# A change to a kernel

A Trainium2 kernel in Tile for eight cores. Each change is traced through the code before it is run; then its result is given, and at the end why.

## The inputs

From the reference program:

~~~python
D_MODEL = 1024
BATCH = 1
SEQ = 256
DEPTH = 1
DEC_BATCH = 1
DEC_SEQ = 2048
PAST_LEN = 128
D_MIX = D_MODEL
N_MIXERS = 4
D_BRANCH = D_MIX // N_MIXERS
N_GROUPS = 4
D_GROUP = D_BRANCH // N_GROUPS
POOL_WINDOWS = (2, 4, 8, 16)
CHUNK = 128
GRID_W = 64
NA_KH_MAX = 8
NA_KW = 16
N_IN_SLICES = 11
D_IN = N_IN_SLICES * D_BRANCH
RMS_EPS = 1e-6
LN_EPS = 1e-5
kernel_name = "hybrid_parallel_group_encoder"
_first_inputs = setup_float32
_narrow_inputs = setup_float32
_drawn_inputs = setup_float32
def setup_float32(seed: int = 0) -> dict:
    key = jax.random.key(0)
    ks = jax.random.split(key, 17)
    f32 = jnp.float32
    n = lambda k, s: jax.random.normal(k, s, f32)
    return {
        "x_prompt": n(ks[0], (BATCH, SEQ, D_MODEL)),
        "x_sample": n(ks[1], (DEC_BATCH, DEC_SEQ, D_MODEL)),
        "c_prompt": n(ks[2], (BATCH, D_MODEL)),
        "c_sample": n(ks[3], (DEC_BATCH, D_MODEL)),
        "norm_g": 1.0 + 0.02 * n(ks[4], (DEPTH, D_MODEL)),
        "w_ada": n(ks[5], (DEPTH, D_MODEL, 3 * D_MODEL)) * (0.5 * D_MODEL ** -0.5),
        "b_ada": 0.02 * n(ks[6], (DEPTH, 3 * D_MODEL)),
        "w_in": n(ks[7], (DEPTH, D_MODEL, D_IN)) * D_MODEL ** -0.5,
        "w_out": n(ks[8], (DEPTH, D_MIX, D_MODEL)) * D_MIX ** -0.5,
        "pool_w": n(ks[9], (DEPTH, N_GROUPS, D_GROUP, D_GROUP)) * D_GROUP ** -0.5,
        "pool_scale": 1.0 + 0.02 * n(ks[10], (DEPTH, D_BRANCH)),
        "sgu_norm_g": 1.0 + 0.02 * n(ks[11], (DEPTH, D_BRANCH)),
        "sgu_w": n(ks[12], (DEPTH, N_GROUPS, CHUNK, CHUNK)) * CHUNK ** -0.5,
        "sgu_b": 1.0 + 0.02 * n(ks[13], (DEPTH, N_GROUPS, CHUNK)),
        "fnet_w": n(ks[14], (DEPTH, N_GROUPS, D_GROUP, D_GROUP)) * D_GROUP ** -0.5,
        "na_rpb": 0.1 * n(ks[15], (DEPTH, N_GROUPS, 2 * NA_KH_MAX - 1, 2 * NA_KW - 1)),
        "final_norm_g": 1.0 + 0.02 * n(ks[16], (D_MODEL,)),
    }
def setup_float32(seed=0):
    import zlib
    import numpy as np
    out = dict(_first_inputs(seed))
    spreads = {}
    factors = {'norm_g': 8.0,
     'b_ada': 4.513,
     'pool_scale': 8.0,
     'sgu_norm_g': 8.0,
     'sgu_b': 8.0,
     'na_rpb': 8.0,
     'final_norm_g': 2.864}
    for name, (base, spread) in spreads.items():
        noise = np.random.default_rng([zlib.crc32(name.encode()), seed]).standard_normal(out[name].shape)
        drawn = base * np.exp(spread * noise) if base else spread * noise
        out[name] = __import__('jax').numpy.asarray(drawn.astype(out[name].dtype))
    for name, factor in factors.items():
        out[name] = (out[name] * factor).astype(out[name].dtype)
    return out
def setup_float32(seed=0):
    out = dict(_narrow_inputs(seed))
    wider = {'pool_scale': 4.62,
     'sgu_norm_g': 6.08,
     'sgu_b': 6.27,
     'na_rpb': 7.51,
     'final_norm_g': 3.37}
    for name, times in wider.items():
        mean = out[name].mean()
        out[name] = (mean + times * (out[name] - mean)).astype(out[name].dtype)
    return out
def setup_float32(seed=0):
    import zlib
    import numpy as np
    out = dict(_drawn_inputs(seed))
    spreads = {}
    factors = {}
    for name, (base, spread) in spreads.items():
        noise = np.random.default_rng([zlib.crc32(name.encode()), seed]).standard_normal(out[name].shape)
        drawn = base * np.exp(spread * noise) if base else spread * noise
        out[name] = __import__('jax').numpy.asarray(drawn.astype(out[name].dtype))
    for name, factor in factors.items():
        out[name] = (out[name] * factor).astype(out[name].dtype)
    return out
def setup_inputs():
    return {k: jnp.asarray(v).astype(jnp.bfloat16) for k, v in setup_float32(0).items()}
~~~

## The kernel

This version passes the check below. Parts that the changes do not touch are left out, as marked.

~~~python
import numpy as np
import ml_dtypes
from concourse import mybir
import concourse.bass as bass
from concourse.libnrt import PhysicalAddress, get_dma_mask_from_physical, logical_to_physical_core_id
BF = mybir.dt.bfloat16
F32 = mybir.dt.float32
AF = mybir.ActivationFunctionType
ALU = mybir.AluOpType
AX = ("core_a", "core_b", "hbm")
G8 = [list(range(8))]
NEG = -1.0e30
# ... lines 13 to 16 left out
def _tables():
# ... lines 18 to 23 left out
    ct = np.zeros((8, 128, 8, 2, 256))
# ... lines 25 to 30 left out
    pt = np.zeros((8, 128, 2, 2, 32))
# ... lines 32 to 58 left out
    for half in range(2):
        cc = 32 * half + 31 - np.arange(32)
# ... lines 61 to 64 left out
        cm[:, half] = np.tile(mm[:, (0 if half == 0 else 24):(40 if half == 0 else 64)], (4, 1))
# ... lines 66 to 73 left out
def kernel(tc, ins, outs):
    nc = tc.nc
    T = {k: nc.inline_tensor(v, name="tab_" + k) for k, v in _tables().items()}
    pid = nc.partition_id()
    POOLE = [mybir.EngineType.Pool]
    def popc(m):
        return bin(m).count("1")
    def phys(arm, rank):
        base = arm.logical - arm.logical % 8
        return PhysicalAddress.from_phys(
            logical_to_physical_core_id(base + rank, arm.pa.node_id, trn_type="TRN2"), arm.pa.node_id)
    def send(cc, arm, d, dst, src, sem, local=None):
        t = phys(arm, d)
        m = get_dma_mask_from_physical(arm.pa.phys, t.phys)
        cc.remote_dma(dst, src, remote_sem=sem, pid=t.pnc, routing_id=t.rid, dma_engine_mask=m, local_sem=local)
        return popc(m)
# ... lines 90 to 94 left out
    es = contextlib.ExitStack()
    with es:
        es.enter_context(tc.manual_schedule())
        sb = es.enter_context(tc.sbuf_pool(name="sb", bufs=1))
        wk = es.enter_context(tc.sbuf_pool(name="wk", bufs=2))
        ps = es.enter_context(tc.psum_pool(name="ps", bufs=8))
        def S(name, shape, dt=BF):
            return sb.tile(shape, dt, name=name)
        def P(shape, dt=F32, name="pb"):
            return ps.tile(shape, dt, name=name, tag="bank")
        xe = S("xe", [128, 2, 8, 256])
        wada = xe[:].rearrange("p a b c -> p (a b c)")[:, 0:3072].rearrange("p (k c) -> p k c", k=8)
        cvec = S("cvec", [128, 2, 8])
        xt = S("xt", [128, 3, 1024])
        bada = S("bada", [1, 384])
        wsrc = ins["w_ada"][0].rearrange("(p k) c -> p k c", k=8)
        nc.scalar.dma_start(out=cvec[:, 0, :], in_=ins["c_sample"][0].rearrange("(p k) -> p k", k=8))
# ... lines 112 to 136 stand in the diff
        zz = S("zz", [1, 128])
        nc.vector.memset(zz[:], 0.0)
        nc.gpsimd.dma_start(out=scr[0:1, 64:1924], in_=ins["na_rpb"].rearrange("o h a b -> o (h a b)"))
        pad = scr[0:1, 0:1]
        nc.gpsimd.dma_start(out=bass.AP(tensor=pad.tensor, offset=pad.offset, ap=[[2048, 1], [1924, 2], [1, 64]]), in_=zz[0:1, :].rearrange("o (a b) -> o a b", a=2))
        blob = S("blob", [128, 1076])
        nc.sync.dma_start(out=blob[:], in_=T["blob"][bass.ds(pid, 1)].rearrange("o p c -> (o p) c"))
# ... lines 144 to 151 left out
        for h in range(4):
            src = scr[0:1, 0:1]
            src = bass.AP(tensor=src.tensor, offset=src.offset + 64 - 24 + 465 * h, ap=[[1, 32], [31, 15], [1, 48]])
            nc.sync.dma_start(out=rtab[32 * h:32 * h + 32], in_=src)
        mhalf = S("mhalf", [128, 1], F32)
        nc.vector.memset(mhalf[:], -0.5)
        ones = S("ones", [1, 2])
# ... lines 159 to 164 stand in the diff
        nc.vector.memset(qbd[:], 0.0)
        pbias = S("pbias", [128, 4, 64])
        nc.vector.memset(pbias[:], NEG)
        pbufs = []
        for i in range(4):
# ... lines 170 to 180 stand in the diff
                nc.tensor.matmul(mps[:, t, :], wada[:, k, t * 128:(t + 1) * 128], csil[:, :, k], start=(k == 0), stop=False)
            nc.tensor.matmul(mps[:, t, :], bada[0:1, t * 128:(t + 1) * 128], ones[:], start=False, stop=True)
        mod_s = S("mod_s", [128, 3, 2], F32)
        junk = S("junk", [128, 1024])
        junk2 = S("junk2", [128, 1024])
        ssq = S("ssq", [128, 3], F32)
# ... lines 187 to 199 stand in the diff
        vE = S("vE", [128, 6, 256])
        kT = [S("kT%d" % ct, [128, 12, 64]) for ct in range(2)]
        landkp = S("landkp", [128, 8, 64])
        landpp = S("landpp", [128, 2, 768])
        kp = S("kp", [128, 2, 32])
        gx = S("gx", [128, 2, 256])
        pp = S("pp", [32, 3, 256])
        halo = [ap for tl in (kT[0], kT[1]) for ap in (tl[:, 0:4, :], tl[:, 8:12, :])] + [vE[:, 0:2, :], vE[:, 4:6, :]]
# ... lines 208 to 224 left out
        def plan_p(r):
            return [((r + j) % 8, landpp[32 * (r % 4):32 * (r % 4) + 32, r // 4, :], pp[:].rearrange("p a b -> p (a b)")) for j in range(8)]
        ces = es.enter_context(contextlib.ExitStack())
        coll = ces.enter_context(tc.collective(replica_groups=G8, shared_outs=[modl[:], landx[:], landkp[:], landpp[:]] + halo, sems=5))
        def exchange(plan, sem, acq):
            for arm in tc.SwitchCoreId(POOLE, n=128):
                r = arm.logical % 8
                sent[arm.logical] = sent.get(arm.logical, 0) + sum(send(coll, arm, d, dst, src, sem, coll.sems[4]) for d, dst, src in plan(r))
                coll.wait_inc(sem, expect(arm, plan), acquire=acq)
        sent = {}
        exchange(plan_m, coll.sems[0], [modl[:]])
        modv = modl[:].rearrange("p r (t i) -> p (r t) i", i=2)
        tpA = [P([128, 4, 256], BF), P([128, 4, 256], BF)]
        tpB = P([128, 8, 64], BF)
        for t in range(3):
            n = NTOK[t]
            nc.vector.tensor_scalar(out=xn[0:n, t], in0=xt[0:n, t], scalar1=rstd[0:n, t:t + 1], scalar2=None, op0=ALU.mult)
        for t in range(3):
            n = NTOK[t]
            for k in range(8):
                dst = tpA[k // 4][:, k % 4, t * 128:(t + 1) * 128] if t < 2 else tpB[:, k, :]
                nc.tensor.transpose(dst, xn[0:n, t, k * 128:(k + 1) * 128], ident[0:n, 0:n])
        cps = P([128, 16], BF)
# ... lines 248 to 264 stand in the diff
        for lo, hi, idx in ((256, 304, 1), (304, 320, 0)):
# ... lines 266 to 271 stand in the diff
        for a in range(4):
            nc.gpsimd.tensor_copy(out=bias[:, a], in_=btab[:, :, 3:11, :])
        nc.gpsimd.tensor_copy(out=pbias[:, :, bass.ds((pid % 2) * 24, 40)], in_=btab[:, bass.ds(pid % 2, 1), bass.ds(7 - pid // 2, 4), :].rearrange("p o r c -> p (o r) c"))
        def proj_ch(s, ct, n=288):
            p_ = P([128, 512])
            for k in range(8):
                nc.tensor.matmul(p_[:, 0:n], win[s][:, k, ct * 128:(ct + 1) * 128], hT[:, k, 0:n], start=(k == 0), stop=(k == 7))
            return p_
        def proj_tok(s, t):
            p_ = P([128, 512])
            for k in range(8):
                nc.tensor.matmul(p_[:, 0:256], hT[:, k, t * 128:t * 128 + 128], win[s][:, k, :], start=(k == 0), stop=(k == 7))
            return p_
        prm = P([128, 3, 2, 32])
        def proj_prm(i, s):
# ... lines 287 to 303 stand in the diff
        for a in range(4):
            for lo, hi, d0, c0 in ((0, 4 - a, 11, 0), (8 - a, 8, 3 - a, 2)):
                if hi <= lo:
                    continue
                v = bias[:, a, :, lo:hi, :]
                nc.vector.tensor_scalar(out=v, in0=v, scalar1=sel[:, c0 + 1:c0 + 2], scalar2=None, op0=ALU.mult)
                for half in range(2):
                    nc.vector.scalar_tensor_tensor(out=bias[:, a, half, lo:hi, :], in0=btab[:, half, d0:d0 + hi - lo, :], scalar=sel[:, c0:c0 + 1], in1=bias[:, a, half, lo:hi, :], op0=ALU.mult, op1=ALU.add)
        for t in range(2):
            p_ = proj_tok(C_IN, t)
            nc.scalar.copy(out=gx[:, t, :], in_=p_[:, 0:256])
# ... lines 315 to 320 stand in the diff
            nc.scalar.activation(out=gv[:, t], in_=p_[:, 0:256], func=AF.Gelu_apprx_tanh)
        proj_prm(2, B_V)
        load_win(D_G)
        for which, nm in ((0, "pool_w"), (1, "fnet_w")):
            for h in range(2):
                nc.sync.dma_start(out=bdw[64 * h:64 * h + 64, which, :, 64 * h:64 * h + 64],
                                  in_=ins[nm][0].rearrange("(ct h) c d -> h c ct d", h=2)[h])
        bB = S("bB", [128, 2, 128])
        for h in range(4):
            nc.sync.dma_start(out=bB[64 * (h % 2):64 * (h % 2) + 64, h // 2, :], in_=ins["sgu_b"][0, h:h + 1, :].broadcast_to([64, 128]))
        prs = S("prs", [128, 3, 2, 32])
        nc.vector.tensor_copy(out=prs[:], in_=prm[:])
        prt = P([32, 3, 2, 128], BF)
        for i in range(3):
            for ct in range(2):
                nc.tensor.transpose(prt[:, i, ct, :], prs[:, i, ct, :], ident[:])
        nc.scalar.activation(out=gv[0:32, 2], in_=prt[:, 2].rearrange("p a b -> p (a b)"), func=AF.Gelu_apprx_tanh)
# ... lines 338 to 368 stand in the diff
                sl = slice(64 * hh, 64 * hh + 64)
                src = p_[sl, 0:288].rearrange("p (t q) -> p t q", q=32)[:, :, ::-1]
                if hh:
# ... lines 372 to 377 stand in the diff
        for ct in range(2):
            p_ = proj_ch(A_IN, ct, 320)
            nc.scalar.copy(out=abuf[:, ct, 8:264], in_=p_[:, 0:256])
            nc.scalar.copy(out=abufp[:, ct, 8:40], in_=p_[:, 256:288])
            nc.vector.tensor_tensor(out=abufp[:, ct, 0:8], in0=p_[:, 288:296], in1=hmask[:, 0:8], op=ALU.mult)
            nc.vector.tensor_tensor(out=abufp[:, ct, 40:48], in0=p_[:, 296:304], in1=hmask[:, 8:16], op=ALU.mult)
            nc.vector.tensor_tensor(out=abuf[:, ct, 0:8], in0=p_[:, 304:312], in1=hmask[:, 16:24], op=ALU.mult)
# ... lines 385 to 396 stand in the diff
        xpp = P([128, 8, 32], BF)
        for k in range(8):
            nc.tensor.transpose(xpp[:, k, :], xt[0:32, 2, k * 128:(k + 1) * 128], ident[0:32, 0:32])
        nc.scalar.copy(out=xpT[:], in_=xpp[:])
        cps2 = P([128, 16], BF)
        nc.tensor.transpose(cps2[:, 0:12], rows[:], ident[0:12, 0:12])
        nc.vector.tensor_copy(out=cols[:, 8:12], in_=cps2[:, 8:12])
        pscale = cols[:, 8:10]
        sgug = cols[:, 10:12]
        pl = S("pl", [128, 2, 288])
        g_ = nc.gpsimd
        for buf, n, o in ((abuf, 256, 0), (abufp, 32, 256)):
            W = n + 16
            s2 = wk.tile([128, 2, 272], BF, name="s2")
            s4 = wk.tile([128, 2, 272], BF, name="s4")
            s8 = wk.tile([128, 272], BF, name="s8")
            s16 = wk.tile([128, 272], BF, name="s16")
            g_.tensor_tensor(out=s2[:, :, 1:W], in0=buf[:, :, 0:W - 1], in1=buf[:, :, 1:W], op=ALU.add)
            g_.tensor_tensor(out=s4[:, :, 2:W - 1], in0=s2[:, :, 1:W - 2], in1=s2[:, :, 3:W], op=ALU.add)
            g_.tensor_tensor(out=s8[:, 4:W - 3], in0=s4[:, 1, 2:W - 5], in1=s4[:, 1, 6:W - 1], op=ALU.add)
            g_.tensor_tensor(out=s16[:, 8:W - 8], in0=s8[:, 4:W - 12], in1=s8[:, 12:W - 4], op=ALU.add)
            for src, sl, ct in ((s2[0:64, 0], slice(0, 64), 0), (s4[64:128, 0], slice(64, 128), 0), (s8[0:64], slice(0, 64), 1), (s16[64:128], slice(64, 128), 1)):
# ... lines 419 to 426 stand in the diff
        def f_bu(ct):
            p_ = proj_ch(B_U, ct)
            return lambda: nc.scalar.activation(out=u[:, ct, :], in_=p_[:, 0:288], func=AF.Gelu_apprx_tanh)
        def f_gate(s, nm, ct):
            p_ = proj_ch(s, ct)
            def fin_():
                th = wk.tile([128, 288], BF, name="th")
                nc.scalar.activation(out=th[:], in_=p_[:, 0:288], func=AF.Tanh, scale=0.5)
                nc.vector.scalar_tensor_tensor(out=sg[nm][:, ct, :], in0=th[:], scalar=1.0, in1=p_[:, 0:288], op0=ALU.add, op1=ALU.mult)
                if nm == "b" and ct == 1:
                    nc.vector.tensor_tensor(out=u[:], in0=u[:], in1=sg["b"][:], op=ALU.mult)
            return fin_
        for ct in range(2):
            f_bu(ct)()
# ... lines 441 to 447 stand in the diff
            if tiles[j] is None:
                s_ps = P([128, 4, 64])
                for ct in range(2):
                    nc.tensor.matmul(s_ps[:], qbd[:, ct, 8].rearrange("p h q -> p (h q)"), landkp[:, :, ct * 32:ct * 32 + 32], start=(ct == 0), stop=(ct == 1))
                bb, W, pb = pbias[:], 256, ppb[:]
            else:
                a, half = tiles[j]
                kc0 = 24 * half
# ... lines 456 to 462 stand in the diff
            sc = wk.tile([128, 320], F32, name="sc")
            nm_ = wk.tile([128, 1], F32, name="nm_")
            fl = lambda ap: ap.rearrange("p r c -> p (r c)")
# ... lines 466 to 471 stand in the diff
            st_[j] = dg
        def att_tr(j):
            dg = st_[j]
            nb = 2 if tiles[j] is None else 4
            if tiles[j] is None:
# ... lines 477 to 488 stand in the diff
            if tiles[j] is None:
                ops = P([128, 2, 64])
                for ct in range(2):
                    for b in range(2):
                        nc.tensor.matmul(ops[:, ct, :], landpp[:, b, 256 + ct * 128:384 + ct * 128], pts[:, b, ct * 64:ct * 64 + 64], start=(b == 0), stop=(b == 1))
                for hh in range(2):
                    sl = slice(64 * hh, 64 * hh + 64)
                    nc.vector.tensor_tensor(out=yT[sl, 6:8, 256:288], in0=ops[sl, :, 32 * hh:32 * hh + 32][:, :, ::-1], in1=sg["d"][sl, :, 256:288], op=ALU.mult)
                return
            a, half = tiles[j]
            if half == 0:
                opst[a] = P([128, 2, 2, 64])
            ops = opst[a]
            vv = vE if a % 2 == 0 else vO
            for ct in range(2):
                for b in range(4):
                    nc.tensor.matmul(ops[:, ct, half, :], vv[:, a // 2 + b, ct * 128:(ct + 1) * 128], pts[:, b, ct * 64:ct * 64 + 64], start=(b == 0), stop=(b == 3))
            if half == 1:
                for hh in range(2):
                    sl = slice(64 * hh, 64 * hh + 64)
                    nc.vector.tensor_tensor(out=yT[sl, 6:8, a * 64:a * 64 + 64].rearrange("p c (h q) -> p c h q", q=32), in0=ops[sl, :, :, 32 * hh:32 * hh + 32][:, :, :, ::-1], in1=sg["d"][sl, :, a * 64:a * 64 + 64].rearrange("p c (h q) -> p c h q", q=32), op=ALU.mult)
        lx = landx[:].rearrange("p r (t c) -> p (r t) c", t=2)
        cw = S("cw", [128, 2, 2, 128])
        sc_s = float(1.0 / np.sqrt(2048.0 * 64.0))
        sc_p = float(1.0 / np.sqrt(256.0 * 64.0))
        pq = S("pq", [128, 2, 2, 288])
        def f_fold():
            nc.vector.tensor_tensor(out=xe[:, 0], in0=lx[:, 0:8, :], in1=lx[:, 8:16, :], op=ALU.add)
            nc.vector.tensor_tensor(out=xe[:, 1], in0=lx[:, 0:8, :], in1=lx[:, 8:16, :], op=ALU.subtract)
        def f_cw():
# ... lines 519 to 523 left out
        def f_dft(ct, f):
            p_ = P([128, 512])
            for par in range(2):
                for lt in range(8):
                    nc.tensor.matmul(p_[:, par * 128:(par + 1) * 128], xe[:, par, lt, ct * 128:(ct + 1) * 128], dft[:, lt, f, par * 128:(par + 1) * 128], start=(lt == 0), stop=(lt == 7))
            for lt in range(2):
                nc.tensor.matmul(p_[:, 256:288], landpp[:, lt, ct * 128:(ct + 1) * 128], dftp[:, lt, f, :], start=(lt == 0), stop=(lt == 1))
            def fin_():
                nc.scalar.mul(out=pq[:, f, ct, 0:256], in_=p_[:, 0:256], mul=sc_s)
                nc.scalar.mul(out=pq[:, f, ct, 256:288], in_=p_[:, 256:288], mul=sc_p)
            return fin_
# ... lines 535 to 538 left out
        def f_sgu0():
# ... lines 540 to 546 left out
        def f_sgu(ct):
            p_ = P([128, 2, 256])
            q_ = P([128, 64])
            for t in range(2):
                nc.tensor.matmul(p_[:, t, :], vnt[:, t, ct * 128:(ct + 1) * 128], swT[:, 2 * ct:2 * ct + 2, :], start=True, stop=True)
            nc.tensor.matmul(q_[:], landvn[:, ct * 128:(ct + 1) * 128], swTp[:, 2 * ct:2 * ct + 2, :], start=True, stop=True)
            def fin_():
                for hh in range(2):
                    sl = slice(64 * hh, 64 * hh + 64)
                    nc.vector.scalar_tensor_tensor(out=yT[sl, 2 + ct, 0:256].rearrange("p (t q) -> p t q", t=2), in0=p_[sl, :, hh * 128:hh * 128 + 128], scalar=sgug[sl, ct:ct + 1], in1=bB[sl, ct:ct + 1, :].broadcast_to([64, 2, 128]), op0=ALU.mult, op1=ALU.add)
# ... lines 557 to 646 stand in the diff
~~~

## The check

Each version is built for the chip and then run in the instruction-level simulator with its race detector on. The run must end, and the outputs must be finite and agree with the reference within bounds. A version can fail by a data race, a semaphore race, a deadlock, NaN or inf, wrong values, a read of memory that it has not written, or a refusal by the build. The simulator fills memory that was never written with NaN and refuses most reads of bytes that still belong to an earlier tile. Tile gives a tile its slot at its first write; tiles of one tag take their slots in the order in which the code first writes them, while other ready work may be reordered; a deadlock over slots is found when the kernel is built.

## Change 1, to the kernel above

~~~diff
--- before.py
+++ after.py
@@ -112,25 +112,25 @@
         nc.scalar.dma_start(out=cvec[:, 1, :], in_=ins["c_prompt"][0].rearrange("(p k) -> p k", k=8))
         nc.sync.dma_start(out=wada[:, 0:4], in_=wsrc[:, 0:4])
         nc.sync.dma_start(out=xt[:, 0, :], in_=ins["x_sample"][0, bass.ds(pid * 256, 128), :])
+        nc.sync.dma_start(out=xt[:, 1, :], in_=ins["x_sample"][0, bass.ds(pid * 256 + 128, 128), :])
         nc.sync.dma_start(out=wada[:, 4:8], in_=wsrc[:, 4:8])
-        nc.sync.dma_start(out=xt[:, 1, :], in_=ins["x_sample"][0, bass.ds(pid * 256 + 128, 128), :])
-        nc.gpsimd.dma_start(out=xt[0:32, 2, :], in_=ins["x_prompt"][0, bass.ds(pid * 32, 32), :])
-        nc.gpsimd.dma_start(out=xt[32:40, 2, :], in_=ins["x_prompt"][0, bass.ds((pid * 32 + 248) % 256, 8), :])
+        nc.scalar.dma_start(out=bada[:], in_=ins["b_ada"][:, :])
+        nc.scalar.dma_start(out=xt[0:32, 2, :], in_=ins["x_prompt"][0, bass.ds(pid * 32, 32), :])
+        nc.scalar.dma_start(out=xt[32:40, 2, :], in_=ins["x_prompt"][0, bass.ds((pid * 32 + 248) % 256, 8), :])
         nc.gpsimd.dma_start(out=xt[40:48, 2, :], in_=ins["x_prompt"][0, bass.ds((pid * 32 + 32) % 256, 8), :])
         nc.gpsimd.dma_start(out=xt[48:56, 2, :], in_=ins["x_sample"][0, bass.ds((pid * 256 + 2040) % 2048, 8), :])
         nc.gpsimd.dma_start(out=xt[56:64, 2, :], in_=ins["x_sample"][0, bass.ds((pid * 256 + 256) % 2048, 8), :])
         ident = S("ident", [128, 128])
         nc.sync.dma_start(out=ident[:], in_=T["ident"][:, :])
-        nc.sync.dma_start(out=bada[:], in_=ins["b_ada"][:, :])
         rows = S("rows", [12, 128])
         nc.sync.dma_start(out=rows[0:8], in_=ins["norm_g"][0].rearrange("(k p) -> k p", p=128))
         winb = S("winb", [128, 4, 8, 256])
         A_IN, A_G, B_U, B_V, B_G, C_IN, C_G, D_Q, D_K, D_V, D_G = range(11)
-        ORDER = (D_K, D_V, C_IN, B_V, D_Q, A_IN, B_U, D_G, B_G, A_G, C_G)
+        ORDER = (D_V, D_K, C_IN, B_V, D_Q, A_IN, B_U, D_G, B_G, A_G, C_G)
         win = {s: winb[:, i % 4] for i, s in enumerate(ORDER)}
         def load_win(s):
             nc.sync.dma_start(out=win[s], in_=ins["w_in"][0][:, s * 256:(s + 1) * 256].rearrange("(k p) c -> p k c", p=128))
-        load_win(D_K)
+        load_win(D_V)
         nc.sync.dma_start(out=rows[8:10], in_=ins["pool_scale"][0].rearrange("(k p) -> k p", p=128))
         nc.sync.dma_start(out=rows[10:12], in_=ins["sgu_norm_g"][0].rearrange("(k p) -> k p", p=128))
         scr = nc.dram_tensor("rpb_scr", [1, 2048], BF)
@@ -159,6 +159,11 @@
         nc.vector.memset(ones[:], 1.0)
         dmy = S("dmy", [1, 2])
         nc.scalar.activation(out=dmy[:], in_=ones[:], func=AF.Gelu_apprx_tanh)
+        cth = S("cth", [128, 2, 8])
+        nc.scalar.activation(out=cth[:], in_=cvec[:], func=AF.Tanh, scale=0.5)
+        csil = S("csil", [128, 2, 8])
+        nc.vector.scalar_tensor_tensor(out=csil[:], in0=cth[:], scalar=1.0, in1=cvec[:], op0=ALU.add, op1=ALU.mult)
+        nc.vector.tensor_scalar(out=csil[:], in0=csil[:], scalar1=0.5, scalar2=None, op0=ALU.mult)
         bdw = S("bdw", [128, 2, 2, 128])
         nc.vector.memset(bdw[:], 0.0)
         qbd = S("qbd", [128, 2, 9, 4, 32])
@@ -170,11 +175,6 @@
             pb = S("pb%d" % i, [128, 8, 64])
             nc.vector.memset(pb[:], 0.0)
             pbufs.append(pb)
-        cth = S("cth", [128, 2, 8])
-        nc.scalar.activation(out=cth[:], in_=cvec[:], func=AF.Tanh, scale=0.5)
-        csil = S("csil", [128, 2, 8])
-        nc.vector.scalar_tensor_tensor(out=csil[:], in0=cth[:], scalar=1.0, in1=cvec[:], op0=ALU.add, op1=ALU.mult)
-        nc.vector.tensor_scalar(out=csil[:], in0=csil[:], scalar1=0.5, scalar2=None, op0=ALU.mult)
         mps = P([128, 3, 2])
         for t in range(3):
             for k in range(8):
@@ -187,13 +187,12 @@
         rstd = S("rstd", [128, 3], F32)
         xn = S("xn", [128, 3, 1024])
         NTOK = (128, 128, 64)
+        nc.vector.memset(ssq[:], 1.0)
         nc.scalar.activation(out=junk[:], in_=xt[:, 0], func=AF.Square, accum_out=ssq[:, 0:1])
         nc.vector.tensor_tensor_reduce(out=junk2[:], in0=xt[:, 1], in1=xt[:, 1], scale=1.0, scalar=0.0, op0=ALU.mult, op1=ALU.add, accum_out=ssq[:, 1:2])
         nc.scalar.activation(out=junk[0:64], in_=xt[0:64, 2], func=AF.Square, accum_out=ssq[0:64, 2:3])
-        for t in range(3):
-            n = NTOK[t]
-            nc.vector.tensor_scalar(out=rstd[0:n, t:t + 1], in0=ssq[0:n, t:t + 1], scalar1=1.0 / 1024, scalar2=1e-6, op0=ALU.mult, op1=ALU.add)
-            nc.gpsimd.tensor_tensor(out=rstd[0:n, t:t + 1], in0=rstd[0:n, t:t + 1], in1=mhalf[0:n], op=ALU.pow)
+        nc.vector.tensor_scalar(out=rstd[:], in0=ssq[:], scalar1=1.0 / 1024, scalar2=1e-6, op0=ALU.mult, op1=ALU.add)
+        nc.gpsimd.tensor_tensor(out=rstd[:], in0=rstd[:], in1=mhalf[:].broadcast_to([128, 3]), op=ALU.pow)
         nc.vector.tensor_copy(out=mod_s[:], in_=mps[:])
         modl = S("modl", [128, 8, 6], F32)
         landx = S("landx", [128, 8, 512])
@@ -248,17 +247,17 @@
         nc.tensor.transpose(cps[:, 0:8], rows[0:8], ident[0:8, 0:8])
         cols = S("cols", [128, 16], F32)
         nc.vector.tensor_copy(out=cols[:, 0:8], in_=cps[:, 0:8])
-        for s in ORDER[1:4]:
-            nc.vector.tensor_copy(out=win[s][0:1, 0, 0:1], in_=modl[0:1, 7, 0:1])
-            load_win(s)
         amul = S("amul", [128, 8, 2], F32)
         nc.vector.scalar_tensor_tensor(out=amul[:], in0=modv[:, 8:16, :], scalar=1.0,
                                        in1=cols[:, 0:8].rearrange("p (k o) -> p k o", o=1).broadcast_to([128, 8, 2]),
                                        op0=ALU.add, op1=ALU.mult)
         hT = S("hT", [128, 8, 320])
+        for s in ORDER[1:4]:
+            nc.vector.tensor_copy(out=win[s][0:1, 0, 0:1], in_=modl[0:1, 7, 0:1])
+            load_win(s)
         for k in range(8):
             src = tpA[k // 4][:, k % 4, :]
-            if k % 2 == 0:
+            if k < 4:
                 nc.vector.tensor_scalar(out=hT[:, k, 0:256], in0=src, scalar1=amul[:, k, 0:1], scalar2=modv[:, k, 0:1], op0=ALU.mult, op1=ALU.add)
             else:
                 nc.scalar.activation(out=hT[:, k, 0:256], in_=src, func=AF.Identity, scale=amul[:, k, 0:1], bias=modv[:, k, 0:1])
@@ -266,6 +265,8 @@
             n = hi - lo
             nc.vector.tensor_tensor(out=hT[:, :, lo:hi], in0=tpB[:, :, lo - 256:hi - 256], in1=amul[:, :, idx:idx + 1].broadcast_to([128, 8, n]), op=ALU.mult)
             nc.vector.tensor_tensor(out=hT[:, :, lo:hi], in0=hT[:, :, lo:hi], in1=modv[:, 0:8, idx:idx + 1].broadcast_to([128, 8, n]), op=ALU.add)
+        gb = S("gb", [128, 8, 2])
+        nc.vector.tensor_scalar(out=gb[:], in0=modv[:, 16:24, :], scalar1=0.5, scalar2=None, op0=ALU.mult)
         for half in range(2):
             nc.gpsimd.tensor_tensor(out=btab[:, half], in0=rtab[:, :, 8 - 8 * half:48 - 8 * half], in1=cmask[:, half:half + 1, :].broadcast_to([128, 15, 40]), op=ALU.add)
         bias = S("bias", [128, 4, 2, 8, 40])
@@ -287,17 +288,31 @@
             for ct in range(2):
                 for k in range(8):
                     nc.tensor.matmul(prm[:, i, ct, :], win[s][:, k, ct * 128:(ct + 1) * 128], hT[:, k, 256:288], start=(k == 0), stop=(k == 7))
+        for t in range(2):
+            p_ = proj_tok(D_V, t)
+            nc.scalar.copy(out=vE[:, 2 + t, :], in_=p_[:, 0:256])
+        proj_prm(1, D_V)
+        load_win(D_Q)
         for ct in range(2):
             p_ = proj_ch(D_K, ct)
             nc.scalar.copy(out=kT[ct][:, 4:8, :].rearrange("p s c -> p (s c)"), in_=p_[:, 0:256])
             nc.vector.tensor_copy(out=kp[:, ct, :], in_=p_[:, 256:288])
-        load_win(D_Q)
-        for t in range(2):
-            p_ = proj_tok(D_V, t)
-            nc.scalar.copy(out=vE[:, 2 + t, :], in_=p_[:, 0:256])
         exchange(plan_kv, coll.sems[1], halo + [landkp[:]])
-        proj_prm(1, D_V)
         load_win(A_IN)
+        gBt = S("gBt", [128, 1024])
+        gB = gBt[:]
+        for hf in range(2):
+            gps = P([128, 512])
+            for k in range(4):
+                nc.tensor.matmul(gps[:, k * 128:(k + 1) * 128], gb[:, 4 * hf + k, 0:1].broadcast_to([128, 128]), ident[:], start=True, stop=True)
+            nc.scalar.copy(out=gB[:, hf * 512:(hf + 1) * 512], in_=gps[:])
+        wout = S("wout", [128, 8, 1024])
+        dft = S("dft", [128, 8, 2, 256])
+        fng = S("fng", [128, 1024])
+        dsrc = T["dft"][bass.ds(pid, 1)].rearrange("o p a b c -> (o p) a b c")
+        def load_wout(i):
+            nc.sync.dma_start(out=wout[:, 2 * i:2 * i + 2], in_=ins["w_out"][0].rearrange("(k p) c -> p k c", p=128)[:, 2 * i:2 * i + 2])
+        load_wout(0)
         sguw = S("sguw", [128, 4, 128])
         nc.sync.dma_start(out=sguw[:], in_=ins["sgu_w"][0].rearrange("h p q -> p h q"))
         nc.vector.tensor_copy(out=sel[:], in_=blob[:, 32:36])
@@ -315,6 +330,7 @@
         exchange(plan_x, coll.sems[2], [landx[:]])
         proj_prm(0, C_IN)
         load_win(B_U)
+        load_wout(1)
         gv = S("gv", [128, 3, 256], F32)
         for t in range(2):
             p_ = proj_tok(B_V, t)
@@ -338,31 +354,15 @@
         nc.vector.tensor_copy(out=pp[:, 0:2, :].rearrange("p a b -> p (a b)"), in_=prt[:, 0:2].rearrange("p a b c -> p (a b c)"))
         vnt = S("vnt", [128, 2, 256])
         mv = S("mv", [128, 3, 2], F32)
+        nc.vector.memset(mv[:], 1.0)
         lrs = S("lrs", [128, 3], F32)
         for t in range(3):
             n = 128 if t < 2 else 32
             st = wk.tile([128, 6], F32, name="st")
             nc.vector.bn_stats(out=st[0:n], in_=gv[0:n, t])
             nc.vector.bn_aggr(out=mv[0:n, t], in_=st[0:n])
-            nc.vector.tensor_scalar(out=lrs[0:n, t:t + 1], in0=mv[0:n, t, 1:2], scalar1=1e-5, scalar2=None, op0=ALU.add)
-            nc.gpsimd.tensor_tensor(out=lrs[0:n, t:t + 1], in0=lrs[0:n, t:t + 1], in1=mhalf[0:n], op=ALU.pow)
-        for t in (2, 0, 1):
-            n = 128 if t < 2 else 32
-            dst = vnt[:, t, :] if t < 2 else pp[:, 2, :]
-            nc.vector.tensor_scalar(out=dst, in0=gv[0:n, t], scalar1=mv[0:n, t, 0:1], scalar2=lrs[0:n, t:t + 1], op0=ALU.subtract, op1=ALU.mult)
-        exchange(plan_p, coll.sems[3], [landpp[:]])
-        vO = S("vO", [128, 5, 256])
-        nc.gpsimd.dma_start(out=vO[0:64], in_=vE[64:128, 0:5, :])
-        nc.gpsimd.dma_start(out=vO[64:128], in_=vE[0:64, 1:6, :])
-        gb = S("gb", [128, 8, 2])
-        nc.vector.tensor_scalar(out=gb[:], in0=modv[:, 16:24, :], scalar1=0.5, scalar2=None, op0=ALU.mult)
-        gBt = S("gBt", [128, 1024])
-        gB = gBt[:]
-        for hf in range(2):
-            gps = P([128, 512])
-            for k in range(4):
-                nc.tensor.matmul(gps[:, k * 128:(k + 1) * 128], gb[:, 4 * hf + k, 0:1].broadcast_to([128, 128]), ident[:], start=True, stop=True)
-            nc.scalar.copy(out=gB[:, hf * 512:(hf + 1) * 512], in_=gps[:])
+        nc.vector.tensor_scalar(out=lrs[:], in0=mv[:, :, 1], scalar1=1e-5, scalar2=None, op0=ALU.add)
+        nc.gpsimd.tensor_tensor(out=lrs[:], in0=lrs[:], in1=mhalf[:].broadcast_to([128, 3]), op=ALU.pow)
         for ct in range(2):
             p_ = proj_ch(D_Q, ct)
             for hh in range(2):
@@ -372,6 +372,14 @@
                     nc.scalar.mul(out=qbd[sl, ct, :, 2 * ct + hh, :], in_=src, mul=0.125)
                 else:
                     nc.vector.tensor_scalar(out=qbd[sl, ct, :, 2 * ct + hh, :], in0=src, scalar1=0.125, scalar2=None, op0=ALU.mult)
+        for t in (2, 0, 1):
+            n = 128 if t < 2 else 32
+            dst = vnt[:, t, :] if t < 2 else pp[:, 2, :]
+            nc.vector.tensor_scalar(out=dst, in0=gv[0:n, t], scalar1=mv[0:n, t, 0:1], scalar2=lrs[0:n, t:t + 1], op0=ALU.subtract, op1=ALU.mult)
+        exchange(plan_p, coll.sems[3], [landpp[:]])
+        vO = S("vO", [128, 5, 256])
+        nc.gpsimd.dma_start(out=vO[0:64], in_=vE[64:128, 0:5, :])
+        nc.gpsimd.dma_start(out=vO[64:128], in_=vE[0:64, 1:6, :])
         load_win(B_G)
         abuf = S("abuf", [128, 2, 272])
         abufp = S("abufp", [128, 2, 48])
@@ -385,12 +393,8 @@
             nc.vector.tensor_tensor(out=abuf[:, ct, 264:272], in0=p_[:, 312:320], in1=hmask[:, 24:32], op=ALU.mult)
         load_win(A_G)
         xpT = S("xpT", [128, 8, 32])
-        wout = S("wout", [128, 8, 1024])
-        dft = S("dft", [128, 8, 2, 256])
-        fng = S("fng", [128, 1024])
-        dsrc = T["dft"][bass.ds(pid, 1)].rearrange("o p a b c -> (o p) a b c")
-        for i in range(4):
-            nc.sync.dma_start(out=wout[:, 2 * i:2 * i + 2], in_=ins["w_out"][0].rearrange("(k p) c -> p k c", p=128)[:, 2 * i:2 * i + 2])
+        load_wout(2)
+        load_wout(3)
         for i in range(2):
             nc.sync.dma_start(out=dft[:, 4 * i:4 * i + 4], in_=dsrc[:, 4 * i:4 * i + 4])
         nc.sync.dma_start(out=fng[:], in_=ins["final_norm_g"][:].rearrange("(o d) -> o d", o=1).broadcast_to([128, 1024]))
@@ -419,8 +423,10 @@
                 g_.tensor_tensor(out=pl[sl, ct, o:o + n], in0=src[:, 8:8 + n], in1=icnt[sl, ct, o:o + n], op=ALU.mult)
             g_.tensor_tensor(out=pl[:, :, o:o + n], in0=pl[:, :, o:o + n], in1=buf[:, :, 8:8 + n], op=ALU.subtract)
         wos = S("wos", [128, 8, 1024])
-        for k in range(8):
+        for k in range(5):
             g_.tensor_tensor(out=wos[:, k, :], in0=wout[:, k, :], in1=gB, op=ALU.mult)
+        def f_wos(k):
+            nc.vector.tensor_tensor(out=wos[:, k, :], in0=wout[:, k, :], in1=gB, op=ALU.mult)
         yT = S("yT", [128, 8, 288])
         u = S("u", [128, 2, 288])
         sg = {nm: S("sg_" + nm, [128, 2, 288]) for nm in "abcd"}
@@ -441,7 +447,7 @@
         load_win(C_G)
         fill = [lambda ct=ct, s=s, nm=nm: f_gate(s, nm, ct) for s, nm in ((D_G, "d"), (B_G, "b"), (A_G, "a"), (C_G, "c")) for ct in range(2)]
         ppb = S("ppb", [128, 4, 64])
-        tiles = [None] + [(a, half) for a in (0, 2, 1, 3) for half in range(2)]
+        tiles = [None] + [(a, half) for a in range(4) for half in range(2)]
         st_ = {}
         opst = {}
         def att_scores(j):
@@ -456,7 +462,7 @@
                 s_ps = P([128, 8, 40])
                 for ct in range(2):
                     nc.tensor.matmul(s_ps[:], qbd[:, ct, 2 * a + half].rearrange("p h q -> p (h q)"), kT[ct][:, a:a + 8, kc0:kc0 + 40], start=(ct == 0), stop=(ct == 1))
-                bb, W, pb = bias[:, a, half], 320, pbufs[half * 2 + a // 2][:, :, kc0:kc0 + 40]
+                bb, W, pb = bias[:, a, half], 320, pbufs[half * 2 + a % 2][:, :, kc0:kc0 + 40]
             st_[j] = (s_ps, bb, W, pb)
         def att_softmax(j):
             s_ps, bb, W, pb = st_[j]
@@ -466,6 +472,9 @@
             nc.vector.tensor_tensor_reduce(out=sc[:, 0:W], in0=fl(s_ps[:]), in1=fl(bb), scale=-1.0, scalar=3.0e38, op0=ALU.add, op1=ALU.min, accum_out=nm_[:])
             sm = wk.tile([128, 1], F32, name="sm")
             nc.scalar.activation(out=pb, in_=sc[:, 0:W].rearrange("p (r c) -> p r c", c=W // (8 if W == 320 else 4)), func=AF.Exp, scale=-1.0, bias=nm_[:], accum_out=sm[:])
+            st_[j] = sm
+        def att_diag(j):
+            sm = st_[j]
             nc.vector.reciprocal(out=sm[:], in_=sm[:])
             dg = wk.tile([128, 128], BF, name="dg")
             nc.vector.tensor_scalar(out=dg[:], in0=ident[:], scalar1=sm[:], scalar2=None, op0=ALU.mult)
@@ -477,12 +486,12 @@
                 pb = ppb
             else:
                 a, half = tiles[j]
-                pb = pbufs[half * 2 + a // 2]
+                pb = pbufs[half * 2 + a % 2]
             pt = P([128, 4, 128])
             for b in range(nb):
                 nc.tensor.matmul(pt[:, b, :], pb[:, 2 * b:2 * b + 2, :].rearrange("p r c -> p (r c)"), dg[:], start=True, stop=True)
             pts = wk.tile([128, 4, 128], BF, name="pts")
-            (nc.scalar.copy if j % 2 else nc.vector.tensor_copy)(out=pts[:, 0:nb], in_=pt[:, 0:nb])
+            nc.scalar.copy(out=pts[:, 0:nb], in_=pt[:, 0:nb])
             st_[j] = pts
         def att_pv(j):
             pts = st_[j]
@@ -557,90 +566,125 @@
                     nc.vector.scalar_tensor_tensor(out=yT[sl, 2 + ct, 256:288], in0=q_[sl, hh * 32:hh * 32 + 32], scalar=sgug[sl, ct:ct + 1], in1=bBp[sl, ct, :], op0=ALU.mult, op1=ALU.add)
                 nc.vector.tensor_tensor(out=yT[:, 2 + ct, :], in0=yT[:, 2 + ct, :], in1=u[:, ct, :], op=ALU.mult)
             return fin_
-        extra = {1: [f_sgu0], 2: [f_fold, f_cw], 4: [lambda: f_sgu(0)], 5: [lambda: f_sgu(1)], 7: [lambda: f_dft(0, 0)], 8: [lambda: f_dft(0, 1)], 9: [lambda: f_dft(1, 0)], 10: [lambda: f_dft(1, 1)]}
+        def f_poolproj():
+            for ct in range(2):
+                p_ = P([128, 512])
+                nc.tensor.matmul(p_[:, 0:288], bdw[:, 0, ct, :], pl[:, ct, :], start=True, stop=True)
+                nc.vector.scalar_tensor_tensor(out=yT[:, ct, :], in0=p_[:, 0:288], scalar=pscale[:, ct:ct + 1], in1=sg["a"][:, ct, :], op0=ALU.mult, op1=ALU.mult)
+        def f_fz():
+            for ct in range(2):
+                p_ = P([128, 512])
+                for f in range(2):
+                    nc.tensor.matmul(p_[:, 0:288], cw[:, f, ct, :], pq[:, f, ct, :], start=(f == 0), stop=(f == 1))
+                nc.vector.tensor_tensor(out=yT[:, 4 + ct, 0:256].rearrange("p (m r) -> p r m", r=2), in0=p_[:, 0:256].rearrange("p (r m) -> p r m", r=2), in1=sg["c"][:, ct, 0:256].rearrange("p (m r) -> p r m", r=2), op=ALU.mult)
+                nc.vector.tensor_tensor(out=yT[:, 4 + ct, 256:288], in0=p_[:, 256:288], in1=sg["c"][:, ct, 256:288], op=ALU.mult)
+        fin = [wout[:], winb[:].rearrange("p a b c -> p (a b c)").rearrange("p (r d) -> p r d", r=8)]
+        finp = hT[:].rearrange("p a b -> p (a b)")[:, 0:2048].rearrange("p (t d) -> p t d", t=2)
+        fo = [xn[:, t] for t in range(3)]
+        KO = (0, 1, 2, 3, 4, 5, 6, 7)
+        def out_sq(c, n, half):
+            nc.scalar.activation(out=junk[0:n, c * 512:(c + 1) * 512], in_=half, func=AF.Square, accum_out=fsq[c][0:n])
+        fsq = [S("fsq%d" % c, [128, 1], F32) for c in range(2)]
+        def out_norm(t, halves, n):
+            for c in range(2):
+                out_sq(c, n, halves[c])
+            fs = wk.tile([128, 2], F32, name="fs")
+            nc.vector.tensor_scalar(out=fs[0:n, 0:1], in0=fsq[0][0:n], scalar1=fsq[1][0:n], scalar2=1.0 / 1024, op0=ALU.add, op1=ALU.mult)
+            nc.vector.tensor_scalar(out=fs[0:n, 0:1], in0=fs[0:n, 0:1], scalar1=1e-6, scalar2=None, op0=ALU.add)
+            nc.gpsimd.tensor_tensor(out=fs[0:n, 1:2], in0=fs[0:n, 0:1], in1=mhalf[0:n], op=ALU.pow)
+            for c in range(2):
+                cs = slice(c * 512, (c + 1) * 512)
+                nc.vector.scalar_tensor_tensor(out=fo[t][0:n, cs], in0=halves[c], scalar=fs[0:n, 1:2], in1=fng[0:n, cs], op0=ALU.mult, op1=ALU.mult)
+        halves = [[], []]
+        def f_out(t, c):
+            cs = slice(c * 512, (c + 1) * 512)
+            p_ = P([128, 512])
+            halves[t].append(p_[:])
+            nc.tensor.matmul(p_[:], ident[:], xt[:, t, cs], start=True, stop=False)
+            for q, k in enumerate(KO):
+                nc.tensor.matmul(p_[:], yT[:, k, t * 128:(t + 1) * 128], wos[:, k, cs], start=False, stop=(q == 7))
+        pst = {}
+        def f_po():
+            po = P([128, 8, 32])
+            for j in range(8):
+                for q, k in enumerate(KO):
+                    nc.tensor.matmul(po[:, j, :], wout[:, k, j * 128:(j + 1) * 128], yT[:, k, 256:288], start=(q == 0), stop=(q == 7))
+            rp = S("rp", [128, 8, 32], F32)
+            rpb = S("rpb", [128, 8, 32])
+            def fin_():
+                nc.vector.tensor_tensor(out=rp[:], in0=po[:], in1=gb[:, :, 1:2].broadcast_to([128, 8, 32]), op=ALU.mult)
+                nc.vector.tensor_tensor(out=rpb[:], in0=rp[:], in1=xpT[:], op=ALU.add)
+            pst["rpb"] = rpb
+            return fin_
+        def f_po2():
+            pot = P([32, 8, 128], BF)
+            for j in range(8):
+                nc.tensor.transpose(pot[:, j, :], pst["rpb"][:, j, :], ident[:])
+            potf = pot[:].rearrange("p a b -> p (a b)")
+            pst["pot"] = [potf[:, 0:512], potf[:, 512:1024]]
+        def close_first():
+            for arm in tc.SwitchCoreId(POOLE, n=128):
+                coll.wait_inc(coll.sems[4], sent[arm.logical], acquire_for_writing=[mod_s[:], kp[:], gx[:], pp[:], kT[0][:, 4:8, :], kT[1][:, 4:8, :], vE[:, 2:4, :]], block_collective=True)
+            ces.close()
+        F = lambda fn, *x: (lambda: fn(*x))
+        extra = {
+            0: fill[0:2], 1: fill[2:4] + [f_sgu0], 2: fill[4:6] + [F(f_sgu, 0), f_fold], 3: fill[6:8] + [F(f_sgu, 1), f_cw],
+            4: [F(f_dft, 0, 0), F(f_dft, 0, 1), f_poolproj],
+            5: [F(f_dft, 1, 0), F(f_dft, 1, 1), f_fz],
+            6: [f_po], 7: [f_po2, F(f_out, 0, 0)], 8: [F(f_out, 0, 1)],
+        }
+        wosk = {2: [5], 3: [6], 4: [7]}
         NT = len(tiles)
+        gcol = {}
         for j in range(NT + 2):
             if j < NT:
                 att_scores(j)
                 att_softmax(j)
-            fe = [fill[j]()] if j < len(fill) else []
-            fe += [g() for g in extra.get(j, [])]
+            fe = [g() for g in extra.get(j, [])]
             if 1 <= j <= NT:
                 att_tr(j - 1)
+            if 2 <= j:
+                att_pv(j - 2)
             for f in fe:
                 if f:
                     f()
-            if 2 <= j:
-                att_pv(j - 2)
-        for ct in range(2):
-            p_ = P([128, 512])
-            nc.tensor.matmul(p_[:, 0:288], bdw[:, 0, ct, :], pl[:, ct, :], start=True, stop=True)
-            nc.vector.scalar_tensor_tensor(out=yT[:, ct, :], in0=p_[:, 0:288], scalar=pscale[:, ct:ct + 1], in1=sg["a"][:, ct, :], op0=ALU.mult, op1=ALU.mult)
-        for ct in range(2):
-            p_ = P([128, 512])
-            for f in range(2):
-                nc.tensor.matmul(p_[:, 0:288], cw[:, f, ct, :], pq[:, f, ct, :], start=(f == 0), stop=(f == 1))
-            nc.vector.tensor_tensor(out=yT[:, 4 + ct, 0:256].rearrange("p (m r) -> p r m", r=2), in0=p_[:, 0:256].rearrange("p (r m) -> p r m", r=2), in1=sg["c"][:, ct, 0:256].rearrange("p (m r) -> p r m", r=2), op=ALU.mult)
-            nc.vector.tensor_tensor(out=yT[:, 4 + ct, 256:288], in0=p_[:, 256:288], in1=sg["c"][:, ct, 256:288], op=ALU.mult)
-        fin = [wout[:], winb[:].rearrange("p a b c -> p (a b c)").rearrange("p (r d) -> p r d", r=8)]
-        finp = hT[:].rearrange("p a b -> p (a b)")[:, 0:2048].rearrange("p (t d) -> p t d", t=2)
-        fo = [xn[:, t] for t in range(3)]
-        KO = (0, 1, 2, 3, 6, 7, 4, 5)
-        def out_norm(t, halves, n):
-            fs = wk.tile([128, 4], F32, name="fs")
-            for c in range(2):
-                nc.scalar.activation(out=junk[0:n, c * 512:(c + 1) * 512], in_=halves[c], func=AF.Square, accum_out=fs[0:n, c:c + 1])
-            nc.vector.tensor_tensor(out=fs[0:n, 2:3], in0=fs[0:n, 0:1], in1=fs[0:n, 1:2], op=ALU.add)
-            nc.vector.tensor_scalar(out=fs[0:n, 2:3], in0=fs[0:n, 2:3], scalar1=1.0 / 1024, scalar2=1e-6, op0=ALU.mult, op1=ALU.add)
-            nc.gpsimd.tensor_tensor(out=fs[0:n, 3:4], in0=fs[0:n, 2:3], in1=mhalf[0:n], op=ALU.pow)
-            for c in range(2):
-                cs = slice(c * 512, (c + 1) * 512)
-                nc.vector.scalar_tensor_tensor(out=fo[t][0:n, cs], in0=halves[c], scalar=fs[0:n, 3:4], in1=fng[0:n, cs], op0=ALU.mult, op1=ALU.mult)
-        po = P([128, 8, 32])
-        for j in range(8):
-            for q, k in enumerate(KO):
-                nc.tensor.matmul(po[:, j, :], wout[:, k, j * 128:(j + 1) * 128], yT[:, k, 256:288], start=(q == 0), stop=(q == 7))
-        rp = S("rp", [128, 8, 32], F32)
-        rpb = S("rpb", [128, 8, 32])
-        nc.vector.tensor_tensor(out=rp[:], in0=po[:], in1=gb[:, :, 1:2].broadcast_to([128, 8, 32]), op=ALU.mult)
-        nc.vector.tensor_tensor(out=rpb[:], in0=rp[:], in1=xpT[:], op=ALU.add)
-        pot = P([32, 8, 128], BF)
-        for j in range(8):
-            nc.tensor.transpose(pot[:, j, :], rpb[:, j, :], ident[:])
-        potf = pot[:].rearrange("p a b -> p (a b)")
+            for k in wosk.get(j, []):
+                f_wos(k)
+            if j == 5:
+                close_first()
+                gl = [finp, fin[0], fin[1]]
+                gcol["es"] = es.enter_context(contextlib.ExitStack())
+                cc = gcol["es"].enter_context(tc.collective(replica_groups=G8, shared_outs=gl, sems=15))
+            if j < NT:
+                att_diag(j)
+            if j == 7:
+                out_norm(2, pst["pot"], 32)
+                for arm in tc.SwitchCoreId(POOLE, n=128):
+                    r = arm.logical % 8
+                    send(cc, arm, 0, finp[32 * (r % 4):32 * (r % 4) + 32, r // 4, :], fo[2][0:32, :], cc.sems[0])
+            if j == 8:
+                out_norm(0, halves[0], 128)
+                for arm in tc.SwitchCoreId(POOLE, n=128):
+                    r = arm.logical % 8
+                    if r:
+                        send(cc, arm, 0, fin[0][:, r, :], fo[0], cc.sems[r])
+        f_out(1, 0)
+        f_out(1, 1)
+        out_norm(1, halves[1], 128)
         for arm in tc.SwitchCoreId(POOLE, n=128):
             r = arm.logical % 8
-            coll.wait_inc(coll.sems[4], sent[arm.logical], acquire_for_writing=[mod_s[:], kp[:], gx[:], pp[:], kT[0][:, 4:8, :], kT[1][:, 4:8, :], vE[:, 2:4, :]], block_collective=True)
-        ces.close()
-        gl = [finp, fin[0], fin[1]]
-        halves = [[], []]
-        for t in range(2):
-            for c in range(2):
-                cs = slice(c * 512, (c + 1) * 512)
-                p_ = P([128, 512])
-                halves[t].append(p_[:])
-                nc.tensor.matmul(p_[:], ident[:], xt[:, t, cs], start=True, stop=False)
-                for q, k in enumerate(KO):
-                    nc.tensor.matmul(p_[:], yT[:, k, t * 128:(t + 1) * 128], wos[:, k, cs], start=False, stop=(q == 7))
-        with tc.collective(replica_groups=G8, shared_outs=gl, sems=3) as cc:
-            for i in range(3):
-                if i == 0:
-                    out_norm(2, [potf[:, 0:512], potf[:, 512:1024]], 32)
-                else:
-                    out_norm(i - 1, halves[i - 1], 128)
-                for arm in tc.SwitchCoreId(POOLE, n=128):
-                    r = arm.logical % 8
-                    if i == 0:
-                        send(cc, arm, 0, finp[32 * (r % 4):32 * (r % 4) + 32, r // 4, :], fo[2][0:32, :], cc.sems[0])
-                    elif r:
-                        send(cc, arm, 0, fin[i - 1][:, r, :], fo[i - 1], cc.sems[i])
-            for i in range(3):
-                for arm in tc.SwitchCoreId(POOLE, n=128):
-                    if arm.logical % 8 == 0:
-                        inc = sum(popc(get_dma_mask_from_physical(phys(arm, s_).phys, arm.pa.phys)) for s_ in range(0 if i == 0 else 1, 8))
-                        cc.wait_inc(cc.sems[i], inc, acquire=[gl[i]])
-        nc.scalar.dma_start(out=outs[0][0].rearrange("(t p) d -> p t d", p=128), in_=finp)
+            if r:
+                send(cc, arm, 0, fin[1][:, r, :], fo[1], cc.sems[7 + r])
+        for arm in tc.SwitchCoreId(POOLE, n=128):
+            if arm.logical % 8 == 0:
+                pc = lambda s_: popc(get_dma_mask_from_physical(phys(arm, s_).phys, arm.pa.phys))
+                cc.wait_inc(cc.sems[0], sum(pc(s_) for s_ in range(8)), acquire=[finp])
+                for t in range(2):
+                    for r in range(1, 8):
+                        cc.wait_inc(cc.sems[7 * t + r], pc(r), acquire=[fin[t][:, r, :]])
         for t in range(2):
             nc.sync.dma_start(out=outs[1][0, 128 * t:128 * t + 128, :], in_=fo[t])
             for r in range(1, 8):
                 (nc.sync if r % 2 == 0 else nc.scalar).dma_start(out=outs[1][0, 256 * r + 128 * t:256 * r + 128 * t + 128, :], in_=fin[t][:, r, :])
+            if t == 0:
+                nc.scalar.dma_start(out=outs[0][0].rearrange("(t p) d -> p t d", p=128), in_=finp)
~~~

### Trace

**Step 1. Inventory, in diff order.**
- Loads: `xt[:, 1]` comes earlier; `bada` and two `xt` row blocks move to the scalar queue; `ORDER` starts with `D_V`, which changes `win` slots 0 and 1.
- `cth`/`csil` move up, ahead of the memsets.
- `ssq` memset to 1.0; `rstd` is computed in one [128, 3] pair of instructions.
- The `load_win` loop for `ORDER[1:4]` moves below `amul`; the `hT` split becomes `k < 4`; `gb` moves up.
- D_V is projected before D_K; `gBt`, `wout`, `dft`, `fng` and `load_wout` come earlier.
- `mv` memset, batched `lrs`; the `qbd` block goes ahead of `exchange(plan_p)`.
- `wos` is split: 5 rows on GpSimd, 3 on Vector through `f_wos`.
- `tiles` order and `pbufs` index change; `att_diag` is split off; `pts` is always copied on Scalar.
- Tail: pool, Fourier, prompt and output projections become entries of `extra`; the second collective opens at j = 5 with 15 semaphores.

**Step 2. Weight slots.** Slot = index mod 4: D_V 0, D_K 1, C_IN 2, B_V 3, D_Q 0, A_IN 1, B_U 2, D_G 3, B_G 0, A_G 1, C_G 2. `load_win(D_Q)` overwrites slot 0 after `proj_prm(1, D_V)`, the last D_V read. `load_win(A_IN)` overwrites slot 1 after both `proj_ch(D_K, ct)`. The first explicit load is `load_win(D_V)`, slot 0, and `ORDER[1:4]` covers D_K, C_IN and B_V. Every slot is filled under its new name before it is read.

**Step 3. Batched statistics.** `ssq[64:128, 2]` is not produced by the Square over `xt[0:64, 2]`. The added `nc.vector.memset(ssq[:], 1.0)` is written ahead of the three accumulations, so the full-height read has data. `mv[32:128, 2]` is covered likewise by `nc.vector.memset(mv[:], 1.0)`. `mhalf[:].broadcast_to([128, 3])` is an SBUF operand on GpSimd, with no PSUM involved.

**Step 4. `csil`, `gb`, `gBt`.** `cvec` is loaded before `cth`. `gb` reads `modv`, which is acquired in `exchange(plan_m...)`. The `gps` matmuls read `gb` and `ident`, both written earlier. These close on program order, from which Tile draws the dependencies.

**Step 5. Attention order.** With `a in range(4)`, indices 1 to 8 are (0,0), (0,1), (1,0), (1,1), (2,0), (2,1), (3,0), (3,1). `pbufs[half * 2 + a % 2]` gives buffers 0, 2, 1, 3, 0, 2, 1, 3, and both places that name it agree. The written columns depend on `kc0 = 24 * half`, and each buffer has one half only, so its zeroed columns stay zero. `st_[j]` holds `sm` until `att_diag(j)` at the end of trip j; `att_tr(j - 1)` reads `dg` one trip later.

**Step 6. The loop's emission rule.** The line `fe = [g() for g in extra.get(j, [])]` calls every entry at once. An entry such as `f_dft` emits its matmuls and returns `fin_`; the `fin_` closures run only later, in `for f in fe: if f: f()`. An entry with no returned closure emits everything at the call. Question: does any direct entry read what a deferred `fin_` of the same trip writes?

**Step 7. Trips 0 to 4 under that rule.**
- j = 0 and 1: gates for d and b; `sg["b"]` and the `u` product land in the trip-1 `fin_` calls. `f_sgu0`'s body is left out.
- j = 2: gates for a; `f_sgu(0)` multiplies `u` inside its own `fin_`, after trip 1.
- j = 3: gates for c; `f_sgu(1)`; `f_cw`, body left out.
- j = 4: `f_dft(0, 0)` and `f_dft(0, 1)` return closures; `f_poolproj` emits directly and reads `pl`, `bdw` and `sg["a"]`, complete since trip 2. It reads nothing from the DFT. After the loop of closures, `pq[:, 0, 0, :]` and `pq[:, 1, 0, :]` are written.

**Step 8. Trip 5.** The entries are `[F(f_dft, 1, 0), F(f_dft, 1, 1), f_fz]`. The first two emit matmuls into two banks and return closures holding `nc.scalar.mul(out=pq[:, f, ct, 0:256], ...)` and the 256:288 counterpart, for ct = 1. Then `f_fz()` runs inside the same list comprehension and emits `nc.tensor.matmul(p_[:, 0:288], cw[:, f, ct, :], pq[:, f, ct, :], ...)`. For ct = 0 the data exists from trip 4. For ct = 1 it reads `pq[:, 0, 1, :]` and `pq[:, 1, 1, :]`, and no earlier instruction in the trace writes either. The writing closures come after `att_tr(4)` and `att_pv(3)`.

Could Tile repair this? Its dependencies follow the traced order, so the later `scalar.mul` is a write after a read and is kept behind the matmul. `pq = S("pq", [128, 2, 2, 288])` has its own name in a `bufs=1` pool and no memset in the printed lines; it got its slot at trip 4's write of ct = 0. Before the change the Fourier block stood after the whole loop, so every closure had run.

The result is 288 columns on 128 partitions of unwritten moving operand per f, feeding `yT[:, 5, :]`, then `f_po` at j = 6 and every `f_out`.

**Step 9. Remaining reads in the tail.** `f_po2` at j = 7 reads `rpb` from trip 6's closure, which is in order. `f_out(0, 0)` at j = 7 needs tokens 0:128 of `yT[6:8]`; `att_pv(4)`, for (1,1), ran at j = 6. `out_norm(0, ...)` at j = 8 follows both halves. `f_out(1, *)` follows `att_pv(8)` at j = 10.

**Step 10. Second collective.** It opens at the end of trip 5 with `fin[0] = wout[:]` in `shared_outs`. `f_po` at j = 6 still reads `wout[:, k, ...]`. On core 0, peers write `fin[0][:, r, :]`, r = 1 to 7, from their own trip 8. Nothing printed makes a peer's send wait for core 0's trip 6; the opening can only account for accessors traced before it. This looks like a cross-core race, though what the opening does with a later local read is not printed. The `winb` and `hT` reads end at j = 3, so the other two landing areas are free by then. Semaphores 0, 1 to 7 and 8 to 14 fit in 15.

**Step 11. PSUM.** Trip 5 takes one bank for scores, two for the DFT, two in `f_fz`, one for `pt`, and one for a new `opst[1]`: seven, with `s_ps` already consumed by the softmax. No cycle is apparent among eight.

**Step 12. Weighing.** The `pq` fault holds on every core and every schedule, and is reached in trip 5. The `wout` race concerns core 0 and later trips. Since the simulator fills unwritten memory with NaN, the `pq` fault might instead be reported as NaN, but its cause is a read of bytes nobody wrote. The forecast is a failure by the read of unwritten `pq[:, :, 1, :]`.

Verdict before the run: it reads memory that it has not written, or goes out of bounds (chance of passing: 4 in 100).

### Result

The version read memory that it had not written, or went out of bounds.

~~~text
concourse.bass_interp.WorkerFailure: Worker process crashed during simulation: 1 (exit code 1), 3 (exit code 1)
Worker 1 raised RuntimeError: Attempt to read data for sbuf tensor pq_6029 (id: 87) accessed memory that's uninitialized
(The other workers' errors are in this exception's `raised`, and on stderr.)
~~~

## Trying a fix

Step 8 found it: worker 1's uninitialized `pq_6029` is `pq[:, :, 1, :]`, read by `f_fz` in trip 5. `f_fz` must run after both DFT closures, so it becomes one. Step 10's later `wout` read by `f_po` also requires opening the second collective after trip 6.

~~~diff
--- before.py
+++ after.py
@@ -631,5 +631,5 @@
             0: fill[0:2], 1: fill[2:4] + [f_sgu0], 2: fill[4:6] + [F(f_sgu, 0), f_fold], 3: fill[6:8] + [F(f_sgu, 1), f_cw],
             4: [F(f_dft, 0, 0), F(f_dft, 0, 1), f_poolproj],
-            5: [F(f_dft, 1, 0), F(f_dft, 1, 1), f_fz],
+            5: [F(f_dft, 1, 0), F(f_dft, 1, 1), lambda: f_fz],
             6: [f_po], 7: [f_po2, F(f_out, 0, 0)], 8: [F(f_out, 0, 1)],
         }
@@ -651,5 +651,5 @@
             for k in wosk.get(j, []):
                 f_wos(k)
-            if j == 5:
+            if j == 6:
                 close_first()
                 gl = [finp, fin[0], fin[1]]
~~~

The list comprehension now only returns `f_fz`; the closure loop runs it after both ct = 1 writers and before trip 6's `f_po`. Its two banks come after the DFT banks have their readers, so slot pressure falls. Opening after trip 6 places every `wout` read ahead of it, and the first send is still in trip 7. The main risk is an unseen race in the per-sender semaphores or in the long-open second collective, since the failed run never reached them. Chance of passing: 80 in 100.

The patched version passed the check.

The pass confirms that `f_fz`, run as the last closure of trip 5, finds `pq` written; the patched version was not run on a chip. This cures the fault and keeps the Fourier block in trip 5, but its matmuls now follow `att_pv(3)`. The try says `wout` "requires" the later opening; no run shows that. That hunk, never tested alone, gives up closing the first collective and opening the second before trip 6.

## Why change 1 failed

The deciding rule comes from the code: a closure's writes exist only once it is called. Tile takes its dependencies from the traced order, so it keeps the late write behind the read. Before the change these lines were protected by their place: the Fourier block stood after the whole loop, when every `fin_` had run.

A chip would give wrong outputs too (not run): the matmuls would take whatever bytes lie in SBUF and spoil `yT[:, 5, :]` and the outputs built on it.

The trace in hindsight. No step that bears on the verdict needs correction. Step 1 is loose in one place: of the output projections for `x_sample` only `f_out(0, 0)` and `f_out(0, 1)` become entries of `extra`, while `f_out(1, 0)` and `f_out(1, 1)` stay after the loop, as step 9 has it. Steps 6 and 8 decided it, and they hold. The recount agrees: seven banks in trip 5, semaphores 0 to 14, buffers 0, 2, 1, 3 repeated, and `att_pv(4)` in trip 6.

The result settles step 12's doubt: the read was refused as uninitialized rather than reported as NaN. Step 7 left `f_sgu0` and `f_cw` open because their bodies are not printed. Step 10's `wout` race rests on an opening whose behaviour is not printed, and no run shows it; the patched version does not have that order, because it opens the second collective after `f_po`.

To carry over. When work is moved into a list whose entries may emit at once or return a deferred closure, check for each entry that emits at once that every buffer slice it reads was written by code already called, not by a closure returned earlier in the same list.
